# A change to a kernel

A Trainium2 kernel in Tile. Each change is traced through the code before it is run; then its result is given, and at the end why.

## The inputs

From the reference program:

~~~python
D_MODEL = 1024
BATCH = 1
SEQ = 256
DEPTH = 2
HEAD_DIM = 64
GDN_WIDTH = 3 * D_MODEL // 8
CONV_WIDTH = D_MODEL // 4
FOX_WIDTH = D_MODEL - GDN_WIDTH - CONV_WIDTH
MIX_WIDTH = GDN_WIDTH + CONV_WIDTH + FOX_WIDTH
GDN_HEADS = GDN_WIDTH // HEAD_DIM
FOX_HEADS = FOX_WIDTH // HEAD_DIM
GDN_SHORT_CONV = 4
GDN_CHUNK = 64
CONV_KERNEL = 31
FOX_BLOCK = 128
FFN_DENSE = ((8 * D_MODEL // 3 + 127) // 128) * 128
N_EXPERTS = 8
TOP_K = 2
FFN_EXPERT = 7 * D_MODEL // 2
MOE_BLOCK = 128
N_DENSE = (DEPTH + 1) // 2
N_MOE = DEPTH // 2
DEEPNORM_ALPHA = (2 * DEPTH) ** 0.25
DEEPNORM_BETA = (8 * DEPTH) ** -0.25
LN_EPS = 1e-5
NORM_EPS = 1e-6
IN_SIZES = (GDN_WIDTH, GDN_WIDTH, GDN_WIDTH, GDN_HEADS, GDN_HEADS, GDN_WIDTH,
            2 * CONV_WIDTH,
            FOX_WIDTH, FOX_WIDTH, FOX_WIDTH, FOX_HEADS)
IN_COLS = sum(IN_SIZES)
DEPTH_2 = 1
CHUNK = 64
Q_BLOCK = 128
A_HEADS = 8
A_HEAD_DIM = 64
A_WIDTH = A_HEADS * A_HEAD_DIM
IDX_HEADS = 4
IDX_DIM = 64
TOPK_MAX = 256
def setup_inputs(seed=0):
    out = dict(first_inputs(seed))
    for name, value in second_inputs(seed + 1).items():
        if name != "x":
            out[name + "_2"] = value
    return out
def setup_inputs(seed=0):
    import zlib
    import numpy as np
    out = dict(_drawn_inputs(seed))
    spreads = {}
    factors = {'gdn_norm_w': 3.026,
     'cnv_dw_b': 3.656,
     'cnv_ln_g': 3.473,
     'cnv_ln_b': 7.7,
     'ffn1_norm_2': 4.639,
     'mix_norm_2': 3.427,
     'a_q_gain_2': 8.0,
     'a_k_gain_2': 8.0,
     'ssm_lambda_re_2': 64.0,
     'ssm_lambda_im_2': 27.8,
     'ssm_log_dt_2': 30.232,
     'ssm_b_re_2': 39.816,
     'ssm_b_im_2': 40.448,
     'ssm_c_re_2': 40.36,
     'ssm_c_im_2': 39.4,
     'mem_norm_2': 8.0,
     'm_q_gain_2': 8.0,
     'm_k_gain_2': 8.0,
     'ffn2_norm_2': 7.118,
     'final_norm_2': 7.762,
     'rel_bias_2': 4.414}
    for name, (base, spread) in spreads.items():
        noise = np.random.default_rng([zlib.crc32(name.encode()), seed]).standard_normal(out[name].shape)
        drawn = base * np.exp(spread * noise) if base else spread * noise
        out[name] = jnp.asarray(drawn.astype(out[name].dtype))
    for name, factor in factors.items():
        out[name] = (out[name] * factor).astype(out[name].dtype)
    return out
~~~

## The kernel

This version passes the check below. Parts that the changes do not touch are left out, as marked.

~~~python
import math
from contextlib import ExitStack, contextmanager
import numpy as np
import concourse.bass as bass
import concourse.tile as tile
from concourse import mybir
F32 = mybir.dt.float32
F32R = mybir.dt.float32r
BF16 = mybir.dt.bfloat16
I32 = mybir.dt.int32
U32 = mybir.dt.uint32
AF = mybir.ActivationFunctionType
# ... lines 13 to 15 left out
P = 128
D = 1024
KC = D // P
# ... lines 19 to 23 left out
NE = 8
CONSTS = [("ident", 128), ("tri", 128), ("tri64", 128), ("one64", 128), ("mcaus", 128), ("iota", 128), ("strict", 128),
          ("anti", 128), ("one16", 128), ("id64", 64), ("mcaus64", 64), ("mstrict64", 64), ("low32", 32), ("id16", 16),
          ("in16", 4), ("even16", 2), ("even32", 2)]
def make_consts():
    i = np.arange(P)
    r, c = i[:, None], i[None, :]
    same = (r // 64) == (c // 64)
    out = {}
    out["ident"] = (r == c)
# ... lines 34 to 80 left out
class Net:
    def __init__(self, ctx, tc, A, dbg=None):
# ... lines 83 to 87 left out
        self.raw = E(tc.tile_pool(name="raw", bufs=4))
# ... lines 89 to 98 left out
        self.ident = self.C["ident"]
# ... lines 100 to 106 left out
        nc.vector.tensor_copy(self.identb, self.ident)
# ... lines 108 to 111 left out
        nc.vector.tensor_copy(self.pair.rearrange("k p (o d) -> k (p o) d", o=2), self.ident[:18, 0:6, None].to_broadcast([18, 6, 64]))
        self.unit = {}
        for n, v in (("m8", -8.0),):
            self.unit[n] = self.cp.tile([18, 18], F32R, name=f"unit_{n}")
            nc.vector.tensor_scalar(self.unit[n], self.ident[:18, :18], v, None, op0=ALU.mult)
# ... lines 117 to 131 left out
    def weights(self, src, n=2048):
        nc = self.nc
        raw = self.extra.pop(0) if self.extra else self.raw.tile([P, 2048], F32, name="raw")
        nc.sync.dma_start(raw[:, :n], src)
        parts = []
        for o in range(0, n, 1024):
            m = min(1024, n - o)
            wh = self.wp.tile([P, 1024], F32R, name="wh")
            nc.scalar.activation(wh[:, :m], raw[:, o:o + m], AF.Copy)
# ... lines 141 to 151 left out
        with self.tc.tile_pool(name="ps", bufs=1, space=bass.MemoryType.PSUM) as pool:
            self.pp, self.tags = pool, tags
            yield
    def ps(self, tag, name):
        return self.pp.tile([P, 512], F32, name=f"{tag}_{name}", tag=tag, bufs=self.tags[tag])
# ... lines 157 to 168 left out
    def proj_a(self, src, xT, tiles=2):
        xh, xl = xT
        parts = self.weights(src, 1024 * tiles)
        ps = self.ps("a", "pA").rearrange("p (t n) -> p t n", t=2)
# ... lines 173 to 178 left out
    def proj_b(self, src, xT, cols=256, nk=8):
        xh, xl = xT
        ps = self.ps("a", "pB").rearrange("p (t n) -> p t n", t=2)
# ... lines 182 to 193 left out
    def proj_s(self, tag, src, xT, cols, sb):
# ... lines 195 to 197 left out
        ps = self.ps("a", "pS")
        for k in range(8):
            self.mm3(ps[:cols, :T], wh[:, k, :], wl[:, k, :], xh[:, k, :], xl[:, k, :], k == 0, k == 7)
        self.nc.scalar.activation(sb, ps[:cols, :T], AF.Copy)
        ps = self.ps(tag, "pSt").rearrange("p (t n) -> p t n", t=2)
        for t in range(2):
            self.nc.tensor.transpose(ps[:, t, :cols], sb[:, t * P:t * P + P], self.ident[:cols, :cols])
        return ps[:, :, :cols]
    def split_t(self, tag, x, hl, kcs, gains=None, src0=0):
# ... lines 207 to 210 left out
        for b in range(0, len(kcs), step):
            sub = kcs[b:b + step]
            ps = self.ps(tag, "tr").rearrange("p (k t n) -> p k t n", k=2, t=2)
            for i, kc in enumerate(sub):
                for t in range(2):
                    o = (src0 + kc - kcs[0]) * P
                    nc.tensor.transpose(ps[:, i, t, :], x[:, t, o:o + P], self.ident)
            if gains is None:
                k0, n = sub[0], len(sub)
                src = ps[:, :n].rearrange("p k t n -> p k (t n)")
                nc.scalar.activation(hi[:, k0:k0 + n, :], src, AF.Copy)
                nc.vector.tensor_tensor(lo[:, k0:k0 + n, :], src, hi[:, k0:k0 + n, :].bitcast(F32), op=ALU.subtract)
            else:
                for i, kc in enumerate(sub):
                    src = ps[:, i].rearrange("p t n -> p (t n)")
                    g = gains[:, kc:kc + 1]
                    nc.scalar.activation(hi[:, kc, :], src, AF.Copy, scale=g)
                    nc.vector.scalar_tensor_tensor(lo[:, kc, :], src, g, hi[:, kc, :].bitcast(F32),
                                                   op0=ALU.mult, op1=ALU.subtract)
    def new_xT(self):
        return (self.ap.tile([P, 8, T], F32R, name="xTh"), self.ap.tile([P, 8, T], F32R, name="xTl"))
    def load_rows(self, t, name, r0, n):
        src = self.A[name]
        self.nc.gpsimd.dma_start(t[:, :n, :], bass.AP(tensor=src.tensor, offset=src.offset + r0 * D,
                                                     ap=[[0, P], [D, n], [1, D]]))
# ... lines 236 to 241 left out
        S = self.nc.scalar
        S.activation(t, src, AF.Exp, scale=-1.0)
        S.activation(t, t, AF.Ln, bias=self.bias(1.0))
        return S.activation(t, t, AF.Exp, scale=-1.0)
    def table(self, name, after=None):
# ... lines 247 to 251 left out
    def ffn(self, fp, s1, s3, s2, xT, evac, spare=iter(())):
# ... lines 253 to 255 left out
        def up(j):
# ... lines 257 to 263 left out
            nc.scalar.activation(hh, s, AF.Copy)
# ... lines 265 to 288 left out
    def mixer1(self, l, x, xT):
        nc, A, ident = self.nc, self.A, self.ident
        V, S, PE = nc.vector, nc.scalar, nc.tensor
# ... lines 292 to 294 left out
        def mm(out, lhsT, rhs, start=True, stop=True, **kw):
            PE.matmul(out, lhsT, rhs, start=bool(start), stop=bool(stop), skip_group_check=True, **kw)
# ... lines 297 to 301 left out
        ps = self.proj_s("g", wS[l], xT, 18, mp.tile([18, T], F32, name="projs", tag="rowf"))
# ... lines 303 to 306 left out
        S.activation(ay, ay, AF.Exp, scale=-1.0)
# ... lines 308 to 320 left out
        ps = self.ps("g", "cum").rearrange("p (t n) -> p t n", t=2)
# ... lines 322 to 332 left out
        rows = mp.tile([18, 2, T], F32R, name="rowsT")
        ps = self.ps("g", "rows")
        for t in range(2):
            PE.transpose(ps[:18, t * P:t * P + P], cum[:, t, 0:18], ident)
        S.activation(rowf, ps[:18, :T], AF.Copy)
        S.activation(rows[:, 0, :], ps[:18, :T], AF.Copy)
        V.tensor_tensor(rows[:, 1, :], rowf, rows[:, 0, :].bitcast(F32), op=ALU.subtract)
# ... lines 340 to 348 left out
        def conv4(out, ps, ct):
            w = cw[:, ct * 4:ct * 4 + 4]
            S.activation(out, ps, AF.Copy, scale=w[:, 3:4])
# ... lines 352 to 364 left out
        def decays(p):
            ps = self.ps("g", "eg")
            for i in range(2):
                mm(ps[:, :T], self.pair[:, p, :], rows[:, i, :], start=not i, stop=i)
            S.activation(EG[:, p, :], ps[:, :T], AF.Exp)
            for h in (2 * p, 2 * p + 1):
                pd = self.ps("g", "dec")[:, :T].rearrange("p (a t n) -> p a t n", a=2, t=2)
                for c in range(2):
                    for a in range(2):
                        row = 6 * a + h
                        mm(pd[half[c], a], ident[:18, row:row + 1].to_broadcast([18, 64]), rowv[:, :, half[c]],
# ... lines 376 to 380 left out
        def pair_front(p):
# ... lines 382 to 410 left out
            for i in range(2):
# ... lines 412 to 416 left out
                S.activation(lb[:, 4 * p + 2 * i:4 * p + 2 * i + 2].rearrange("p i r c -> p (i r c)"), pl, AF.Copy)
# ... lines 418 to 429 left out
        def invert32(p):
# ... lines 431 to 452 left out
            for q in (0, 64):
# ... lines 454 to 456 left out
                S.activation(x5[hi], px[hi], AF.Copy)
            yield
            pu = self.ps("g", "u64")[:, :P].rearrange("p (i n) -> p i n", i=4)
            for q in (0, 64):
# ... lines 461 to 463 left out
                S.activation(tu[lo, :, 32:64], pu[lo], AF.Copy)
            yield
        def token_k(p):
            kbg[p], kd[p] = (mp.tile([P, 2, P], F32, name=f"{n}{p}") for n in ("kbg", "kd"))
            ps = self.ps("g", "ktok")
            for t in range(2):
                PE.transpose(ps[:, t * P:t * P + P], kqs[p][:, 0, t * P:t * P + P], ident)
# ... lines 471 to 475 left out
        def value(ps, c):
# ... lines 477 to 482 left out
            for t in range(2):
                PE.transpose(ps[:, t * P:t * P + P], v[:, t * P:t * P + P], ident)
# ... lines 485 to 493 left out
        def solve(p):
# ... lines 495 to 505 left out
            S.activation(ut[:, :, p * P:p * P + P], pu[:, :T].rearrange("p (t n) -> p t n", t=2), AF.Copy)
            for c in range(2):
                S.activation(wT[:, p, :].rearrange("p (t n) -> p t n", t=2)[:, :, half[c]],
                             pw[c][:, :P].rearrange("p (t n) -> p t n", t=2), AF.Copy)
# ... lines 510 to 515 left out
        def spare(c):
            names = TILES_A[2 * c:2 * c + 2]
            ps = self.proj_a(wA[l, c][:, :1024 * len(names)], xT, tiles=len(names))
            for i, n in enumerate(names):
                if n[0] == "v":
                    value(ps[:, i, :], int(n[1]))
                else:
                    S.activation({"b": glu[:, 0:2], "a": glu[:, 2:4], "f": foxqk[:, 0:3], "g": foxqk[:, 3:6]}[n[0]][:, int(n[1]), :],
                                 ps[:, i, :], AF.Copy)
# ... lines 525 to 535 left out
        def fox():
# ... lines 537 to 540 left out
            S.activation(fv[:, :, 0:256], ps, AF.Copy)
            yield
            ps = self.proj_b(wB[l, 1], xT)
            S.activation(fv[:, :, 256:384], ps[:, :, 0:128], AF.Copy)
            S.activation(gate[:, :, 0:128], ps[:, :, 128:256], AF.Copy)
            yield
            for t in range(2):
# ... lines 548 to 550 left out
                pr = mp.tile([P, 6, T], F32, name="fp")
                for hs in ((0, 2), (1, 3), (4,), (5,)):
                    pl = self.ps("f", "fl").rearrange("p (i n) -> p i n", i=2)
                    for i, h in enumerate(hs):
                        for a in range(2):
                            mm(pl[:, i, :], self.unit["m8"][:, 12 + h:13 + h].to_broadcast([18, P]), rows[:, a, :],
# ... lines 557 to 570 left out
                for h0 in (0, 2, 4):
                    pt = self.ps("f", "fpt").rearrange("p (h s n) -> p h s n", h=2, s=2)
                    for i in range(2):
                        for tt in range(t + 1):
                            PE.transpose(pt[:, i, tt, :], pr[:, h0 + i, tt * P:tt * P + P], ident)
                    pT[h0] = mp.tile([P, 2, 2, P], F32, name="fpT", bufs=3)
                    S.activation(pT[h0][:, :, :t + 1, :], pt[:, :, :t + 1, :], AF.Copy)
# ... lines 578 to 595 left out
        def scan():
# ... lines 597 to 601 left out
            for j in range(4):
# ... lines 603 to 631 left out
                S.activation(o_sb[r, t, :], po[r, :384], AF.Copy)
# ... lines 633 to 671 left out
        def gates():
            gsg = late[3]
            ps = self.proj_b(wB[l, 2], xT)
            S.activation(gate[:, :, 128:384], ps, AF.Copy)
# ... lines 676 to 683 left out
        for c in range(2):
            g = msc[:, 3 + c:4 + c]
            S.activation(mT[0][:, 3 + c, :], cv[:, c, :], AF.Copy, scale=g)
# ... lines 687 to 711 left out
    def layer_norm_T(self, tag, r, st, rows, n=4, silu=False):
# ... lines 713 to 719 left out
        xT = self.new_xT()
        for h in range(2):
            s = slice(h * 512, h * 512 + 512)
            for t in range(2):
                nc.vector.scalar_tensor_tensor(r[:, t, s], r[:, t, s], mv[:, t, 0:1], rows[:, 0, s], op0=ALU.subtract, op1=ALU.mult)
                nc.vector.scalar_tensor_tensor(r[:, t, s], r[:, t, s], rs[:, t:t + 1], rows[:, 1, s], op0=ALU.mult, op1=ALU.add)
            self.split_t(tag, r, xT, range(4 * h, 4 * h + 4), src0=4 * h)
        return xT
    def layer_norm_x(self, r, st, rows):
        nc = self.nc
        mv, rs = self.ap.tile([P, 2, 2], F32, name="bnmv"), self.ap.tile([P, 2], F32, name="bnrs")
        self.table(LOGEXP, nc.scalar.activation(rs, st[:, :, 0, 0], AF.Copy))
# ... lines 732 to 734 left out
        for t in range(2):
            nc.vector.scalar_tensor_tensor(r[:, t, :], r[:, t, :], mv[:, t, 0:1], rows[:, 0, :], op0=ALU.subtract, op1=ALU.mult)
            nc.vector.scalar_tensor_tensor(r[:, t, :], r[:, t, :], rs[:, t:t + 1], rows[:, 1, :], op0=ALU.mult, op1=ALU.add)
        return r
    def to_T(self, tag, x):
        xT = self.new_xT()
# ... lines 741 to 744 left out
        r, st = x, self.new_stats()
        def evac(t, h, ps):
            s = slice(h * 512, h * 512 + 512)
            nc.vector.scalar_tensor_tensor(r[:, t, s], x[:, t, s], ALPHA, ps, op0=ALU.mult, op1=ALU.add)
            nc.vector.bn_stats(out=st[:, t, h, :], in_=r[:, t, s])
        self.ffn(fp, lambda j: A["ffn_w1"][j], lambda j: A["ffn_w3"][j], lambda j: A["ffn_w2"][j], xT, evac, spare)
        return r, st
    def moe(self, fp, x, xT):
        nc, A, ident = self.nc, self.A, self.ident
        V, S, PE = nc.vector, nc.scalar, nc.tensor
        ps = self.proj_s("t", A["router"], xT, NE, fp.tile([NE, T], F32, name="projs"))
        lg = fp.tile([P, 2, NE], F32, name="lg")
        V.tensor_copy(lg, ps)
        sel, gt = fp.tile([P, 2, NE], F32, name="sel"), fp.tile([P, 2, NE], F32, name="gt")
        iota = self.C["iota"]
        m8, f8, o2 = fp.tile([P, 2, 8], F32, name="m8"), fp.tile([P, 2, 2], F32, name="f8"), fp.tile([P, 2, 2, NE], F32, name="oh8")
        i8 = fp.tile([P, 2, 8], U32, name="i8")
        for t in range(2):
            V.max(out=m8[:, t, :], in_=lg[:, t, :])
            V.max_index(out=i8[:, t, :], in_max=m8[:, t, :], in_values=lg[:, t, :])
        V.tensor_copy(f8, i8[:, :, 0:2])
        V.tensor_tensor(o2, iota[:, None, None, :NE].to_broadcast([P, 2, 2, NE]), f8[:, :, :, None].to_broadcast([P, 2, 2, NE]), op=ALU.is_equal)
        V.tensor_tensor(sel, o2[:, :, 0], o2[:, :, 1], op=ALU.add)
        ps = self.ps("t", "pos").rearrange("p (t n) -> p t n", t=2)
        for t in range(2):
            if t:
                PE.matmul(ps[:, t, :NE], self.ones, sel[:, 0, :], start=True, stop=False, skip_group_check=True)
            PE.matmul(ps[:, t, :NE], self.C["strict"], sel[:, t, :], start=not t, stop=True, skip_group_check=True)
        pos = fp.tile([P, 2, NE], F32, name="pos")
        V.scalar_tensor_tensor(pos, ps[:, :, :NE], 1.0, sel, op0=ALU.add, op1=ALU.mult)
        V.tensor_scalar(pos, pos, -1.0, None, op0=ALU.add)
        xh, xl = fp.tile([P, 2, D], F32R, name="xtokh"), fp.tile([P, 2, D], F32R, name="xtokl")
        for t in range(2):
            S.activation(xh[:, t, :], x[:, t, :], AF.Copy)
            V.tensor_tensor(xl[:, t, :], x[:, t, :], xh[:, t, :].bitcast(F32), op=ALU.subtract)
        oh = fp.tile([P, 2, NE, P], F32R, name="oh")
        for e in range(NE):
            for t in range(2):
                V.tensor_scalar(oh[:, t, e, :], iota, pos[:, t, e:e + 1], None, op0=ALU.is_equal)
        def gather(e):
            g = (fp.tile([P, 8, 2 * P], F32R, name="xeh", bufs=2), fp.tile([P, 8, 2 * P], F32R, name="xel", bufs=2))
            for k in range(8):
                pg = self.ps("t", "gat").rearrange("p (a n) -> p a n", a=2)
                for a, src in enumerate((xh, xl)):
                    for t in range(2):
                        PE.matmul(pg[:, a, :], src[:, t, k * P:k * P + P], oh[:, t, e:e + 2, :],
                                  start=t == 0, stop=t == 1, skip_group_check=True)
                S.activation(g[0][:, k, :], pg[:, 0, :], AF.Copy)
                self.last = V.tensor_copy(g[1][:, k, :], pg[:, 1, :])
            return g
        def up(e, b, xe):
            o = slice((e % 2) * P, (e % 2) * P + P)
            pp = []
            for nm in ("moe_w1", "moe_w3"):
                ps = self.ps("a", "up")
                k0 = 0
                for c in range(2):
                    for wh, wl in self.weights(A[nm][e, b, c]):
                        for k in range(2):
                            s = slice(k * 512, k * 512 + 512)
                            self.mm3(ps, xe[0][:, k0, o], xe[1][:, k0, o], wh[:, s], wl[:, s], k0 == 0, k0 == 7)
                            k0 += 1
                pp.append(ps)
            s = fp.tile([P, 512], F32, name="mos", bufs=2)
            self.last = S.activation(s, pp[0], AF.Silu)
            V.tensor_tensor(s, s, pp[1], op=ALU.mult)
            return s
        def down(e, b, s, py):
            pt = self.ps("t", "hT")
            for i in range(4):
                PE.transpose(pt[:, i * P:i * P + P], s[:, i * P:i * P + P], ident)
            hh, hl = fp.tile([P, 4, P], F32R, name="moh", bufs=2), fp.tile([P, 4, P], F32R, name="mol", bufs=2)
            ptv = pt.rearrange("p (k n) -> p k n", k=4)
            S.activation(hh, ptv, AF.Copy)
            V.tensor_tensor(hl, ptv, hh.bitcast(F32), op=ALU.subtract)
            k = 0
            for c in range(2):
                for wh, wl in self.weights(A["moe_w2"][e, 2 * b + c]):
                    for h in range(2):
                        hs = slice(h * 512, h * 512 + 512)
# ... lines 825 to 831 stand in the diff
                V.tensor_tensor(yl[:, hs], py[h], yh[:, hs].bitcast(F32), op=ALU.subtract)
            for t in range(2):
                for h in range(2):
                    hs = slice(h * 512, h * 512 + 512)
                    pc = self.ps("t", "comb")
# ... lines 837 to 852 stand in the diff
        V.tensor_scalar(g[:, 2], g[:, 1], 1.0, None, op0=ALU.add)
        V.reciprocal(g[:, 2], g[:, 2])
        V.tensor_tensor(g[:, 3], g[:, 1], g[:, 2], op=ALU.mult)
        for t in range(2):
            V.tensor_scalar(gt[:, t, :], o2[:, t, 0], g[:, 2, t:t + 1], None, op0=ALU.mult)
            V.scalar_tensor_tensor(gt[:, t, :], o2[:, t, 1], g[:, 3, t:t + 1], gt[:, t, :], op0=ALU.mult, op1=ALU.add)
        acc = x
        with self.tc.issue_after(self.last.ins):
            V.tensor_scalar(acc, x, ALPHA, None, op0=ALU.mult)
        for e in range(NE):
            py = None
# ... lines 864 to 869 stand in the diff
                    if prev[1] == 6:
                        combine(prev[0], prev[3])
                if b == 0:
                    py = [self.ps("y", "y0"), self.ps("y", "y1")]
                prev = (e, b, s, py)
            if e % 2 and e + 1 < NE:
                xe = gather(e + 1)
        down(*prev)
        combine(prev[0], prev[3])
        pc = self.ps("t", "cnt")
        for t in range(2):
            PE.matmul(pc[:, :NE], self.ones, sel[:, t, :], start=t == 0, stop=t == 1)
        mxf, mxi = fp.tile([P, 1], F32, name="mxf"), fp.tile([P, 1], I32, name="mxi")
        V.tensor_reduce(mxf, pc[:, :NE], axis=AX.X, op=ALU.max)
        V.tensor_copy(mxi, mxf)
        most = nc.values_load(mxi[0:1, 0:1], min_val=0, max_val=T)
        with self.tc.If(most > P):
            ecur = fp.tile([P, 1], F32, name="ecur")
            V.memset(ecur, 0.0)
            with self.tc.For_i(0, NE, 1) as e:
                one = fp.tile([P, 2, NE], F32, name="one")
                V.tensor_scalar(one[:, 0, :], iota[:, :NE], ecur, None, op0=ALU.is_equal)
                V.tensor_scalar(ecur, ecur, 1.0, None, op0=ALU.add)
                pe, ge = fp.tile([P, 2], F32, name="pe"), fp.tile([P, 2], F32, name="ge")
                for dst, src in ((pe, pos), (ge, gt)):
                    for t in range(2):
                        V.tensor_tensor(one[:, 1, :], one[:, 0, :], src[:, t, :], op=ALU.mult)
                        V.tensor_reduce(dst[:, t:t + 1], one[:, 1, :], axis=AX.X, op=ALU.add)
                V.tensor_scalar(pe, pe, -float(P), None, op0=ALU.add)
                o2, oT2 = fp.tile([P, 2, P], F32, name="o2", tag="xel", bufs=2), fp.tile([P, 2, P], F32, name="oT2", tag="xel", bufs=2)
                pt, pg = self.ps("t", "o2"), self.ps("t", "g2")
                for t in range(2):
                    V.tensor_scalar(o2[:, t, :], iota, pe[:, t:t + 1], None, op0=ALU.is_equal)
                    PE.transpose(pt[:, t * P:t * P + P], o2[:, t, :], ident)
                    PE.matmul(pg[:, 0:1], o2[:, t, :], ge[:, t:t + 1], start=t == 0, stop=t == 1)
                V.tensor_copy(oT2, pt[:, :T].rearrange("p (t n) -> p t n", t=2))
                g2 = fp.tile([P, 1], F32, name="g2")
                V.tensor_copy(g2, pg[:, 0:1])
                x2 = fp.tile([P, 8, P], F32, name="x2", tag="xeh", bufs=2)
                for k in range(8):
                    pg = self.ps("t", "g2")
                    for i in range(4):
# ... lines 912 to 918 stand in the diff
                        ps = self.ps("a", "up2")
                        for c in range(2):
                            w = self.raw.tile([P, 2048], F32, name="raw")
                            nc.sync.dma_start(w, A[nm][bass.ds(e, 1), b, c].rearrange("o p n -> (o p) n"))
                            for k in range(4):
                                PE.matmul(ps, x2[:, 4 * c + k, :], w[:, k * 512:k * 512 + 512], start=c + k == 0, stop=c + k == 4)
                        pp.append(ps)
                    s2 = fp.tile([P, 512], F32, name="mos", bufs=2)
                    S.activation(s2, pp[0], AF.Silu)
                    V.tensor_tensor(s2, s2, pp[1], op=ALU.mult)
                    pt = self.ps("t", "hT2")
                    for i in range(4):
                        PE.transpose(pt[:, i * P:i * P + P], s2[:, i * P:i * P + P], ident)
                    h2 = fp.tile([P, 4, P], F32, name="h2", tag="moh", bufs=2)
                    V.tensor_copy(h2, pt.rearrange("p (k n) -> p k n", k=4))
                    for c in range(2):
                        w = self.raw.tile([P, 2048], F32, name="raw")
                        nc.sync.dma_start(w, A["moe_w2"][bass.ds(e, 1), 2 * b + c].rearrange("o p n -> (o p) n"))
                        for h in range(2):
                            py = self.ps("a", "y2")
                            hs = slice(h * 512, h * 512 + 512)
                            for k in range(2):
                                PE.matmul(py, h2[:, 2 * c + k, :], w[:, k * 1024 + h * 512:k * 1024 + h * 512 + 512], start=k == 0, stop=k == 1)
                            if b + c == 0:
                                V.tensor_scalar(y2[:, hs], py, g2, None, op0=ALU.mult)
                            else:
                                V.scalar_tensor_tensor(y2[:, hs], py, g2, y2[:, hs], op0=ALU.mult, op1=ALU.add)
                for t in range(2):
                    for h in range(2):
                        hs = slice(h * 512, h * 512 + 512)
                        py = self.ps("a", "y2")
                        PE.matmul(py, oT2[:, t, :], y2[:, hs], start=True, stop=True)
                        V.tensor_tensor(acc[:, t, hs], acc[:, t, hs], py, op=ALU.add)
        return acc
    def rms_T(self, tag, tp, x, gains, silu=False):
        nc = self.nc
        ss = tp.tile([P, 2], F32, name="rmss", bufs=2)
        xn = tp.tile([P, 2, D], F32, name="rmsx")
        for t in range(2):
            nc.scalar.activation(xn[:, t, :], x[:, t, :], AF.Square, accum_out=ss[:, t:t + 1])
        last = self.rsqrt(ss, ss, 1.0 / D, 1e-6)
        if silu:
            self.table(SILU, last)
        for t in range(2):
            nc.vector.tensor_scalar(xn[:, t, :], x[:, t, :], ss[:, t:t + 1], None, op0=ALU.mult)
        xT = self.new_xT()
        self.split_t(tag, xn, xT, range(8), gains=gains)
        return xT
    def ffn2(self, fp, i, x, final=None):
        A, nc = self.A, self.nc
        xT = self.rms_T("a", fp, x, self.col2(f"f{i}n"), silu=True)
        r = x
        def evac(t, h, ps):
            s = slice(h * 512, h * 512 + 512)
            nc.vector.scalar_tensor_tensor(r[:, t, s], ps, 0.5, x[:, t, s], op0=ALU.mult, op1=ALU.add)
        w, o = A[f"ffn{i}_in"], A[f"ffn{i}_out"]
        self.ffn(fp, lambda j: w[j], lambda j: w[11 + j], lambda j: o[j], xT, evac)
        return r
    def norm_heads(self, tp, ps, n, gain, out, tag="g"):
        nc = self.nc
        w = n * T
        pv = ps.rearrange("p c t -> p (c t)")
        sq = tp.tile([P, 512], F32, name="nhsq", bufs=2)
        last = nc.scalar.activation(sq[:, :w], pv, AF.Square)
        if tag == "a":
            self.table(LOGEXP, last)
        p2 = self.ps(tag, "nh")
        nc.tensor.matmul(p2[:, :w], self.C["one64"], sq[:, :w], start=True, stop=True)
        self.rsqrt(sq[:, :w], p2[:, :w], 1.0 / 64, 1e-6)
        nc.vector.scalar_tensor_tensor(out, pv, gain, sq[:, :w], op0=ALU.mult, op1=ALU.mult)
    def discretize(self):
        nc, A = self.nc, self.A
        V, S = nc.vector, nc.scalar
        self.p2 = self.cp.tile([P, N2], F32, name="p2")
        nc.gpsimd.dma_start(self.p2, A["pcol2"])
        c2 = self.col2
        self.mag = self.cp.tile([P, 8], F32, name="mag")
        def sm(name):
            return self.cp.tile([P, 8], F32, name=name)
        lr, li = c2("lre"), c2("lim")
# ... lines 999 to 1033 left out
    def prepare2(self, tp):
        nc, A, ident = self.nc, self.A, self.ident
        V, S, PE = nc.vector, nc.scalar, nc.tensor
# ... lines 1037 to 1042 left out
        mem, xn = tp.tile([P, 2, D], F32, name="mem"), tp.tile([P, D], F32, name="memsq")
        nc.gpsimd.dma_start(mem, A["mem"])
        ss = tp.tile([P, 2], F32, name="memss")
# ... lines 1046 to 1048 left out
        self.rsqrt(ss, ss, 1.0 / D, 1e-6)
# ... lines 1050 to 1052 left out
        mT = tuple(tp.tile([P, 8, T], F32R, name=f"memT{i}") for i in range(2))
# ... lines 1054 to 1056 left out
        ps = self.proj_a(A["mem_k"], mT)
        self.norm_heads(tp, ps, 2, c2("mkg"), self.mkT.rearrange("p c t -> p (c t)"), "a")
        yield
        ps = self.proj_b(A["mem_v"], mT)
        S.activation(self.mv, ps, AF.Copy)
        yield
        rb, bk = tp.tile([32, 8], F32, name="rb"), tp.tile([32, 512], F32, name="bk")
        nc.gpsimd.dma_start(rb, A["rel_bias"])
        nc.gpsimd.dma_start(bk, A["buckets"])
        ps = self.ps("a", "bv")
        PE.matmul(ps[:8, :], rb, bk, start=True, stop=True)
        bv = tp.tile([8, 512], F32, name="bv")
# ... lines 1069 to 1077 left out
        bb = tp.tile([P, 2, 8, 2, 16], F32, name="bb")
        V.memset(bb, 0.0)
        V.memset(self.cT, 0.0)
        t3, t4 = tp.tile([P, 8, 16], F32, name="t3s"), tp.tile([P, 8, 16], F32, name="t4s")
# ... lines 1082 to 1087 left out
        for i in range(2):
            for hf in range(2):
                ps = self.ps("a", "bbT")
                PE.transpose(ps[:, :P], bb[:, i, 4 * hf:4 * hf + 4].rearrange("p s g c -> p (s g c)"), ident)
# ... lines 1092 to 1098 left out
        tb = tp.tile([P, 2, 8, T], F32, name="tb")
# ... lines 1100 to 1104 left out
        e1, e2 = tp.tile([P, 8, P], F32, name="e1"), tp.tile([P, 8, P], F32, name="e2")
# ... lines 1106 to 1124 left out
    def mixer2(self, x):
        nc, A, ident = self.nc, self.A, self.ident
        V, S, PE = nc.vector, nc.scalar, nc.tensor
        mp, c2 = self.mp, self.col2
        xT = self.rms_T("g", mp, x, c2("mxn"))
        wA = A["w2_in_a"]
        half = (slice(0, 64), slice(64, 128))
        def mm(out, lhsT, rhs, start=True, stop=True, **kw):
            PE.matmul(out, lhsT, rhs, start=bool(start), stop=bool(stop), skip_group_check=True, **kw)
# ... lines 1134 to 1139 left out
        ps = self.proj_a(wA[2], xT)
        S.activation(us, ps, AF.Copy)
        ps = self.proj_a(wA[0], xT)
        S.activation(ki, ps[:, 0, :], AF.Copy)
        self.norm_heads(mp, ps[:, 1:2, :], 1, c2("akg"), ka)
        ps = self.proj_a(wA[1], xT)
        S.activation(qi, ps, AF.Copy)
        ps = self.proj_s("g", A["w2_in_s"], xT, 68, mp.tile([68, T], F32, name="projs"))
# ... lines 1148 to 1225 left out
        def split(tags, src, n):
            hl = tuple(mp.tile([P, n, T], F32R, name=f"{t}s", tag=t) for t in tags)
            S.activation(hl[0], src, AF.Copy)
            V.tensor_tensor(hl[1], src, hl[0].bitcast(F32), op=ALU.subtract)
            return hl
        def softmax(out, lgt, nh, scale):
# ... lines 1232 to 1238 left out
            for h in range(nh):
                last = S.activation(out[:, h, :], out[:, h, :], AF.Copy, scale=sx[:, 2, h:h + 1])
            return last
        om = mp.tile([P, 2, T], F32, name="om")
        def memory(t):
# ... lines 1244 to 1254 left out
            for o in range(2):
                pt = self.ps("g", "mpt")
                for i in range(2):
                    for m in range(2):
                        PE.transpose(pt[:, (2 * i + m) * P:(2 * i + m) * P + P], lgt[:, 2 * i + o, m * P:m * P + P], ident)
                pT = mp.tile([P, 4, P], F32, name="mpT", bufs=2)
                S.activation(pT, pt.rearrange("p (i n) -> p i n", i=4), AF.Copy)
# ... lines 1262 to 1268 left out
        def attend(t):
# ... lines 1270 to 1287 left out
            for m in range(t + 1):
                for h in range(0, 8, 4):
                    pt = self.ps("g", "apt").rearrange("p (h n) -> p h n", h=4)
                    for i in range(4):
                        PE.transpose(pt[:, i, :], bt[:, h + i, m * P:m * P + P], ident)
                    S.activation(pT[:, m, h:h + 4, :], pt, AF.Copy)
# ... lines 1294 to 1299 left out
            self.last2 = S.activation(oT[0][:, :, ts], pv, AF.Copy)
            V.tensor_tensor(oT[1][:, :, ts], pv, oT[0][:, :, ts].bitcast(F32), op=ALU.subtract)
            yield
        G = [mp.tile([P, 2, D], F32, name=f"gate{b}") for b in range(3)]
        def gates():
            for b in (2, 1, 0):
                for c in range(4):
                    ps = self.proj_b(A["w2_in_g"][4 * b + c], xT)
                    S.activation(G[b][:, :, c * 256:c * 256 + 256], ps, AF.Copy)
# ... lines 1309 to 1378 left out
    def finish(self, tp, x, out):
        nc = self.nc
        rows = tp.tile([P, 2, D], F32, name="rows")
        self.load_rows(rows, "fin", 0, 1)
        ss = tp.tile([P, 2], F32, name="rmss", bufs=2)
        y = tp.tile([P, 2, D], F32, name="rmsx")
        for t in range(2):
            nc.scalar.activation(y[:, t, :], x[:, t, :], AF.Square, accum_out=ss[:, t:t + 1])
            self.rsqrt(ss[:, t:t + 1], ss[:, t:t + 1], 1.0 / D, 1e-6)
            nc.vector.scalar_tensor_tensor(y[:, t, :], x[:, t, :], ss[:, t:t + 1], rows[:, 0, :], op0=ALU.mult, op1=ALU.mult)
# ... lines 1389 to 1413 left out
def pack_first(I):
    out = {"consts": make_consts()}
    w = I["w_in"]
    a = np.concatenate([w[:, :, W_IN_A], zeros(2, D, 128)], 2)
    out["w_in_a"] = pack_a(a)
    out["w_in_b"] = pack_b(w[:, :, W_IN_B])
    out["w_in_s"] = pack_b(w[:, :, W_IN_S], 18)[:, 0]
    out["w_out"] = pack_b(I["w_out"])
    cols = {}
    for l in range(2):
        cw = I["gdn_conv_w"][l]
        cw = np.concatenate([cw[:, 384:768], cw[:, 0:384], cw[:, 768:]], 1)
        rowp = np.concatenate([I["gdn_dt_bias"][l], zeros(6), I["fox_f_bias"][l], I["gdn_a_log"][l]])
        cols[f"rowp{l}"] = np.broadcast_to(rowp, (P, 24))
        cols[f"cw{l}"] = cw.reshape(4, 9, P).transpose(2, 1, 0).reshape(P, 36)
        cols[f"mix{l}"] = chan(I["mix_scale"][l], 8)
        cols[f"gnw{l}"] = np.concatenate([I["gdn_norm_w"][l]] * 2)[:, None]
        cols[f"dww{l}"] = I["cnv_dw_w"][l].reshape(31, 2, P).transpose(2, 1, 0).reshape(P, 62)
        cols[f"dwb{l}"] = chan(I["cnv_dw_b"][l], 2)
        cols[f"clg{l}"] = chan(I["cnv_ln_g"][l], 2)
        cols[f"clb{l}"] = chan(I["cnv_ln_b"][l], 2)
    out["pcol1"] = np.ascontiguousarray(np.concatenate([cols[n] for n, _ in PCOLS1], 1))
    out["ln_mix"] = np.concatenate([np.stack([I["ln_mix_g"][l], I["ln_mix_b"][l]]) for l in range(2)])
    out["ln_ffn"] = np.concatenate([np.stack([I["ln_ffn_g"][l], I["ln_ffn_b"][l]]) for l in range(2)])
    out["ffn_w1"] = pack_a(I["ffn_w1"][0])
    out["ffn_w3"] = pack_a(I["ffn_w3"][0])
    out["ffn_w2"] = pack_rows(I["ffn_w2"][0])
    out["router"] = pack_b(I["moe_router"][0], NE)[0]
    for n in ("moe_w1", "moe_w3"):
        w = I[n][0].reshape(NE, 2, 4, P, 7, 512).transpose(0, 4, 1, 3, 2, 5)
        out[n] = np.ascontiguousarray(w).reshape(NE, 7, 2, P, 2048)
    out["moe_w2"] = pack_rows(I["moe_w2"][0])
    return out
W2_A = [896 + i % 64 for i in range(128)] + [512 + i % 64 for i in range(128)] + list(range(640, 896))
W2_A += list(range(964, 1220)) + list(range(0, 512)) + list(range(1220, 1476))
W2_S = list(range(576, 640)) + list(range(960, 964))
def pack_second(I):
    out = {"limit": make_limit(), "buckets": make_buckets(), "rel_bias": I["rel_bias_2"]}
    w = I["w_in_2"][0]
    out["w2_in_a"] = pack_a(w[:, W2_A])
    out["w2_in_s"] = pack_b(w[:, W2_S], 68)[0]
    out["w2_in_g"] = pack_b(w[:, 1476:])
    out["mem"] = np.ascontiguousarray(I["mem_2"][0].reshape(2, P, D).transpose(1, 0, 2))
    out["mem_k"] = pack_a(I["w_mem_kv_2"][0][:, :256])[0]
    out["mem_v"] = pack_b(I["w_mem_kv_2"][0][:, 256:])[0]
    out["w_o_m"] = pack_rows(I["w_o_m_2"][0])
    out["w_o_a"] = pack_b(I["w_o_a_2"][0], 512)
    out["w_glu"] = np.concatenate([pack_rows(I["w_glu_2"][0][:, :D]), pack_rows(I["w_glu_2"][0][:, D:])])
    out["w2_out"] = pack_b(I["w_out_2"][0])
    for i in (1, 2):
        out[f"ffn{i}_in"] = pack_a(I[f"ffn{i}_w_in_2"][0])
        out[f"ffn{i}_out"] = pack_rows(I[f"ffn{i}_w_out_2"][0])
    out["fin"] = I["final_norm_2"]
    cols = {"f1n": chan(I["ffn1_norm_2"][0], 8), "f2n": chan(I["ffn2_norm_2"][0], 8),
            "mxn": chan(I["mix_norm_2"][0], 8), "men": chan(I["mem_norm_2"][0], 8), "sd": chan(I["ssm_d_2"][0], 2)}
    for n, m in (("aqg", "a_q_gain_2"), ("akg", "a_k_gain_2"), ("mqg", "m_q_gain_2"), ("mkg", "m_k_gain_2")):
        cols[n] = np.concatenate([I[m][0]] * 2)[:, None]
    cols["lre"], cols["lim"] = (chan(I[n][0].reshape(-1), 8) for n in ("ssm_lambda_re_2", "ssm_lambda_im_2"))
    cols["ldt"] = chan(np.repeat(I["ssm_log_dt_2"][0], 64), 8)
    for n, m in (("bre", "ssm_b_re_2"), ("bim", "ssm_b_im_2")):
        cols[n] = I[m][0].reshape(8, P, 16).transpose(1, 0, 2).reshape(P, 128)
    for n, m in (("cre", "ssm_c_re_2"), ("cim", "ssm_c_im_2")):
        cols[n] = I[m][0].transpose(0, 2, 1).reshape(8, P, 16).transpose(1, 0, 2).reshape(P, 128)
    out["pcol2"] = np.ascontiguousarray(np.concatenate([cols[n] for n, _ in PCOLS2], 1))
    return out
def build(tc, A, out):
    with ExitStack() as ctx:
        net = Net(ctx, tc, A)
        nc = tc.nc
        def pool(name):
            return tc.tile_pool(name=name, bufs=1)
        x = net.ap.tile([P, 2, D], F32, name="x")
        nc.sync.dma_start(x, A["x"])
        net.discretize()
        with net.banks(a=2, g=4, f=2), pool("mix0") as net.mp:
            r, st = net.mixer1(0, x, net.to_T("g", x))
        with net.banks(a=4, acc=4), pool("ffn0") as fp:
            rows = net.load_rows(fp.tile([P, 2, D], F32, name="rows"), "ln_mix", 0, 2)
            xT = net.layer_norm_T("a", r, st, rows, silu=True)
            r, st = net.residual_ffn1(fp, 0, r, xT, net.prepare2(fp))
        with net.banks(a=2, g=4, f=2), pool("mix1") as net.mp:
            rows = net.load_rows(net.mp.tile([P, 2, D], F32, name="rows", tag="lb"), "ln_ffn", 0, 2)
            xT = net.layer_norm_T("g", r, st, rows, 2)
            r, st = net.mixer1(1, r, xT)
# ... lines 1498 to 1505 stand in the diff
                    nc.vector.bn_stats(out=st[:, t, h, :], in_=r[:, t, h * 512:h * 512 + 512])
            x = net.layer_norm_x(r, st, rows)
        with net.banks(a=4, acc=4), pool("ffn1") as fp:
            x = net.ffn2(fp, 1, x)
        with net.banks(a=2, g=4, f=2), pool("mix2") as net.mp:
            x = net.mixer2(x)
        with net.banks(a=4, acc=4), pool("ffn2") as fp:
            x = net.ffn2(fp, 2, x)
            net.finish(fp, x, out)
def kernel(**inputs):
    import concourse.bacc as _bacc
    from concourse.bass_utils import run_bass_kernel_spmd as _run
    I = {k: np.asarray(v) for k, v in inputs.items()}
    arrays = {**pack_first(I), **pack_second(I)}
    arrays["x"] = np.ascontiguousarray(I["x"][0].reshape(2, P, D).transpose(1, 0, 2))
    nc = _bacc.Bacc("TRN2", target_bir_lowering=False, num_devices=1)
    feeds, A = {}, {}
    for name, a in arrays.items():
        a = np.ascontiguousarray(a)
        feeds[f"in_{name}_dram"] = a
        A[name] = nc.dram_tensor(f"in_{name}_dram", a.shape, mybir.dt.from_np(a.dtype), kind="ExternalInput").ap()
    out = nc.dram_tensor("out_0_dram", (1, T, D), F32, kind="ExternalOutput").ap()
    with tile.TileContext(nc, schedule_with_timeline_sim=True) as tc:
        build(tc, A, out)
    r = _run(nc, [feeds], core_ids=[0])
    return r.results[0]["out_0_dram"]
~~~

## The check

Each version is built for the chip and then run in the instruction-level simulator with its race detector on. The run must end, and the outputs must be finite and agree with the reference within bounds. A version can fail by a data race, a semaphore race, a deadlock, NaN or inf, wrong values, a read of memory that it has not written, or a refusal by the build. The simulator fills memory that was never written with NaN and refuses most reads of bytes that still belong to an earlier tile. Tile gives a tile its slot at its first write; tiles of one tag take their slots in the order in which the code first writes them, while other ready work may be reordered; a deadlock over slots is found when the kernel is built.

## Change 1, to the kernel above

~~~diff
--- before.py
+++ after.py
@@ -825,7 +825,7 @@
                         self.mm3(py[h], hh[:, k, :], hl[:, k, :], wh[:, hs], wl[:, hs], b == 0 and k == 0, b == 6 and k == 3)
                     k += 1
         def combine(e, py):
-            yh, yl = fp.tile([P, D], F32R, name="yh"), fp.tile([P, D], F32R, name="yl")
+            yh, yl = fp.tile([P, 2, D], F32R, name="y").rearrange("p a n -> a p n")
             for h in range(2):
                 hs = slice(h * 512, h * 512 + 512)
                 S.activation(yh[:, hs], py[h], AF.Copy)
@@ -837,16 +837,19 @@
                     PE.matmul(pc, ohT[:, e, t, :], yh[:, hs], start=True, stop=False)
                     PE.matmul(pc, ohT[:, e, t, :], yl[:, hs], start=False, stop=True)
                     V.scalar_tensor_tensor(acc[:, t, hs], pc, gt[:, t, e:e + 1], acc[:, t, hs], op0=ALU.mult, op1=ALU.add)
-        early = [fp.tile([P, 2048], F32, name=f"early_{t}", tag=t, bufs=n) for t, n in (("early", 1), ("xeh", 2), ("xel", 2))]
+        def places():
+            ohf = oh.bitcast(F32)
+            ohT = fp.tile([P, NE, 2, P], F32R, name="ohT")
+            for e in range(0, NE, 2):
+                pt = self.ps("t", "ohT").rearrange("p (e t n) -> p e t n", e=2, t=2)
+                for i in range(2):
+                    for t in range(2):
+                        PE.transpose(pt[:, i, t, :], ohf[:, t, e + i, :], ident)
+                S.activation(ohT[:, e:e + 2], pt, AF.Copy)
+            return ohT
+        early = [tp.tile([P, 2048], F32, name=f"early_{t}", tag=t, bufs=n)
+                 for tp, t, n in ((fp, "early", 1), (fp, "xeh", 2), (fp, "xel", 2), (fp, "y", 1), (fp, "ohT", 1), (fp, "rows", 1), (self.ap, "xTh", 1), (self.ap, "xTl", 1))]
         prev, xe = None, gather(0)
-        ohf = oh.bitcast(F32)
-        ohT = fp.tile([P, NE, 2, P], F32R, name="ohT")
-        for e in range(0, NE, 2):
-            pt = self.ps("t", "ohT").rearrange("p (e t n) -> p e t n", e=2, t=2)
-            for i in range(2):
-                for t in range(2):
-                    PE.transpose(pt[:, i, t, :], ohf[:, t, e + i, :], ident)
-            S.activation(ohT[:, e:e + 2], pt, AF.Copy)
         g = fp.tile([P, 4, 2], F32, name="g")
         V.tensor_tensor(g[:, 0], m8[:, :, 1], m8[:, :, 0], op=ALU.subtract)
         self.table(SILU, S.activation(g[:, 1], g[:, 0], AF.Exp))
@@ -864,6 +867,8 @@
             for b in range(7):
                 if (e, b) == (0, 1):
                     self.extra = early
+                if (e, b) == (0, 6):
+                    ohT = places()
                 s = up(e, b, xe)
                 if prev is not None:
                     down(*prev)
@@ -912,7 +917,7 @@
                         src = (xh, xl)[i // 2].bitcast(F32)
                         PE.matmul(pg[:, :P], src[:, i % 2, k * P:k * P + P], o2[:, i % 2, :], start=i == 0, stop=i == 3)
                     V.tensor_copy(x2[:, k, :], pg[:, :P])
-                y2 = fp.tile([P, D], F32, name="y2", tag="yh")
+                y2 = fp.tile([P, D], F32, name="y2", tag="y")
                 for b in range(7):
                     pp = []
                     for nm in ("moe_w1", "moe_w3"):
@@ -1498,8 +1503,8 @@
         with net.banks(a=4, y=2, t=2), pool("moe") as fp:
             rows = net.load_rows(fp.tile([P, 2, D], F32, name="rows"), "ln_mix", 2, 2)
             xT = net.layer_norm_T("t", r, st, rows)
+            r = net.moe(fp, r, xT)
             rows = net.load_rows(fp.tile([P, 2, D], F32, name="rows"), "ln_ffn", 2, 2)
-            r = net.moe(fp, r, xT)
             st = net.new_stats()
             for t in range(2):
                 for h in range(2):
~~~

### Trace

1. The diff, hunk by hunk.
 - `combine`: two tiles `yh`, `yl` ([P, D] F32R each) become the halves of one [P, 2, D] tile, tag "y".
 - The `ohT` block moves into `places()`, and its tag "ohT" is written later. It uses PSUM tag "t".
 - `early` grows from 3 tiles to 8, adding tags "y", "ohT", "rows" in `fp` and "xTh", "xTl" in `self.ap`.
 - `ohT = places()` runs at (e, b) == (0, 6), before `up`.
 - `y2` takes tag "y" instead of "yh".
 - In `build`, the `load_rows` of "ln_ffn" moves from before `net.moe` to after it.

2. Who pops which early tile? `self.extra = early` is set at (0, 1). `up(0,1)` calls `weights` for two names and two c, which is 4 pops: early, xeh, xel, y. Then `down(*prev)` with prev = (0, 0) calls `weights` twice: ohT, rows. `up(0,2)` calls it four times: xTh, xTl, then two tiles of `raw`. All 8 are written by `nc.sync.dma_start(raw[:, :n], src)` with n = 2048, so every column read by `raw[:, o:o + m]` was written. Nothing of the list stays unwritten, and the list is empty before (0, 3).

3. Tag "y", one slot. The first write is early_y in `up(0,1)`, and its readers are that call's split instructions. The next tile of the tag is `combine(0)`'s, which runs when prev[1] == 6, that is at (1, 0) after `down`. Later come combine(1) to combine(7), the last one after the loop, then `y2` in the If. Could a wait for the slot loop back? Each new tile needs only the previous tile's readers, and those stand earlier in code: splits, then the matmuls of `comb`. No cycle forms.

4. Tag "ohT", one slot. early_ohT is filled in the `down` for (0, 0), in trip (0, 1). `places()` writes the real tile at (0, 6), five trips later. Does `combine` read `ohT` before that? The first `combine` is in trip (1, 0). The name is assigned in `moe` itself, so the closure sees it, and the local `ohT` in `places` is returned. The loop e = 0, 2, 4, 6 fills pairs 0-1, 2-3, 4-5 and 6-7, so all 8 experts exist, t = 0 and 1 both. No unwritten part is read.

5. Operands of `places`. `oh` has its own tag and is still needed by `gather(2)`, `gather(4)` and `gather(6)`, so at (0, 6) its bytes are live and unchanged after the one-hot loop. The transposes write PSUM through `self.ps("t", "ohT")`: 2*2*128 fp32 = 512 columns, one 2 KiB bank. Tag "t" has two slots under `banks(a=4, y=2, t=2)`. The transposes do not accumulate over each other, and ScalarE evacuates each bank whole. The neighbours on "t" are `hT` tiles of `down`, each read by ScalarE and VectorE in the same call, so slots turn over. The "y" accumulators are in a separate PSUM tag; `first_mm` clears, as the Trainium skill's PSUM page says, only the bank it writes. An open sum in a y bank is therefore untouched.

6. Does the move change the ScalarE function? `S.activation(..., AF.Copy)` now runs between Silu calls. The Trainium skill on ScalarE activation tables says copy is filler in every set, so the values do not depend on the active set.

7. Tag "rows", one slot. The ln_mix rows are read in `layer_norm_T` before `net.moe`. early_rows is written in trip (0, 1). The ln_ffn rows are now requested after `net.moe`. Under the old order the ln_ffn tile would be written before early_rows and read in `layer_norm_x` after `moe`, so early_rows would wait on something far later. The move removes that: order ln_mix, early_rows, ln_ffn, each after the readers of the one before. `load_rows` fills both rows with n = 2 before `layer_norm_x` reads `rows[:, 0, :]` and `rows[:, 1, :]`.

8. Tags "xTh" and "xTl" in `self.ap`. `xT` reaches `moe(self, fp, x, xT)`, where the only reader is `self.proj_s("t", A["router"], xT, ...)`. The gathered operands come from `xh`, `xl`, which are the separate tags "xtokh", "xtokl". So the slot is free after the router matmuls, long before `up(0,2)`. The next `new_xT` is in `ffn2`, after the MoE phase. The size is 8*256*4 = 8192 bytes with T = 256, equal to 2048 fp32. The `bufs` of pool `ap` is in a left-out line; nothing printed contradicts the explicit 1.

9. Tags "xeh", "xel", two slots. `gather(0)` takes one each, the early pair the other. `gather(2)` comes after `up(1,6)`, when the early pair has been split, so the existing rotation is kept.

10. Legality of `yh, yl = ....rearrange("p a n -> a p n")`. The view has leading size 2; unpacking takes index 0 and index 1, each [P, D] with a partition step of one row of the tile and unit step inside. The Trainium skill on SBUF asks that partitions come from dim 0, and after the index is dropped that holds. `yh[:, hs]` with 512 columns is a normal matmul operand, and `bitcast(F32)` keeps 4 bytes. Whether the view type iterates is builder behaviour not printed; integer indexing itself is ordinary.

11. Values of combine. `yh` writes columns 0-1023, `yl` columns 1024-2047 of the one tile, so halves do not overlap. ScalarE writes yh, VectorE reads it and writes yl, TensorE reads both; these go through the one tracked tile.

12. Space. yh + yl were 4 KiB each and "y" is 8 KiB; `y2` at 4 KiB fits in it. ohT (8*2*128*4 = 8192 bytes), rows and xT keep their size. SBUF growth is zero.

13. Ordering of `acc`. `issue_after(self.last.ins)` still names the last VectorE copy of `gather(0)`, set before it; `places` does not set `self.last`. `x` is read into xh and xl earlier, and the overwrite by ALPHA remains ordered by tile dependence.

14. Weighing: the riskiest new access is the DMA into early_rows and early_xTh/xTl. It is closed by the moved `load_rows` and by the router being the sole reader of `xT`. The remaining doubt is the unpacking of a view. The forecast is a pass.

Verdict before the run: it passes the check (chance of passing: 85 in 100).

### Result

The version passed the check.

## Why change 1 passed

A near version deadlocked:

~~~text
DeadlockException: Deadlock detected!
Tile rows_15802 (needed by I-15803, InstDMACopy from kernel.py::234) is waiting for a slot of tag 'rows' (without tag= or offset=, a tile's tag is its name) of pool 'moe' (bufs=1); all of that tag's slots are held by early_rows_6661.
Tile early_ohT_6660 (needed by I-6952, InstDMACopy from kernel.py::135) is waiting for a slot of tag 'ohT' of pool 'moe' (bufs=1); all of that tag's slots are held by ohT_6722.
[cut]
~~~

From that version to this one:

~~~diff
--- before.py
+++ after.py
@@ -838,15 +838,17 @@
                     PE.matmul(pc, ohT[:, e, t, :], yl[:, hs], start=False, stop=True)
                     V.scalar_tensor_tensor(acc[:, t, hs], pc, gt[:, t, e:e + 1], acc[:, t, hs], op0=ALU.mult, op1=ALU.add)
+        def places():
+            ohf = oh.bitcast(F32)
+            ohT = fp.tile([P, NE, 2, P], F32R, name="ohT")
+            for e in range(0, NE, 2):
+                pt = self.ps("t", "ohT").rearrange("p (e t n) -> p e t n", e=2, t=2)
+                for i in range(2):
+                    for t in range(2):
+                        PE.transpose(pt[:, i, t, :], ohf[:, t, e + i, :], ident)
+                S.activation(ohT[:, e:e + 2], pt, AF.Copy)
+            return ohT
         early = [tp.tile([P, 2048], F32, name=f"early_{t}", tag=t, bufs=n)
                  for tp, t, n in ((fp, "early", 1), (fp, "xeh", 2), (fp, "xel", 2), (fp, "y", 1), (fp, "ohT", 1), (fp, "rows", 1), (self.ap, "xTh", 1), (self.ap, "xTl", 1))]
         prev, xe = None, gather(0)
-        ohf = oh.bitcast(F32)
-        ohT = fp.tile([P, NE, 2, P], F32R, name="ohT")
-        for e in range(0, NE, 2):
-            pt = self.ps("t", "ohT").rearrange("p (e t n) -> p e t n", e=2, t=2)
-            for i in range(2):
-                for t in range(2):
-                    PE.transpose(pt[:, i, t, :], ohf[:, t, e + i, :], ident)
-            S.activation(ohT[:, e:e + 2], pt, AF.Copy)
         g = fp.tile([P, 4, 2], F32, name="g")
         V.tensor_tensor(g[:, 0], m8[:, :, 1], m8[:, :, 0], op=ALU.subtract)
@@ -866,4 +868,6 @@
                 if (e, b) == (0, 1):
                     self.extra = early
+                if (e, b) == (0, 6):
+                    ohT = places()
                 s = up(e, b, xe)
                 if prev is not None:
~~~

The place that could break is tag "ohT", one slot in pool "moe", now shared by `early_ohT` and the real `ohT`. Tile fills a tag in the order in which the code first writes its tiles, and with one slot a later tile needs the earlier one released.

In the near version `ohT` was written before the expert loop and read by `combine` until `combine(prev[0], prev[3])` after the loop. `early_ohT` is popped by `down` in trip (0, 1), so it needed a slot held until reads that stand later in code and depend on that very `down`. That is a cycle. The message names it: early_ohT_6660 waits for 'ohT', held by ohT_6722. Its other line, rows_15802 waiting on early_rows_6661, is likely a consequence: the splits that would free early_rows write tiles of the tag `wh`, and tiles of one tag are first written in code order, here after those of the stuck early_ohT.

Here `ohT = places()` runs at `(e, b) == (0, 6)`. `early_ohT` is written and split in trip (0, 1), five trips earlier, so its slot is free. The first `combine` is in trip (1, 0), so the assignment precedes every read, and `oh` remains intact in its own tag. The deciding rule is the stated Tile slot order, with the message confirming the holder. The moved `load_rows` follows the same order for "rows"; undoing that move alone was not run.

On a chip. No chip run of this version is shown, and a pass in the simulator leaves that open.

The trace in hindsight. The forecast was right. Step 4 decided it: it puts the `early_ohT` fill at (0, 1), `places()` at (0, 6) and the first `combine` at (1, 0), an order that excludes the cycle. It tests only reads of unwritten data there, though, and does not say that the earlier placement would deadlock; step 14 then ranks rows and the xT tiles as the riskiest instead. Step 7 applies the same reasoning correctly to "rows". Step 8 rested on a left-out line for the `bufs` of `ap`, and step 10 left open whether the rearranged view unpacks; the pass settles both for the build and simulator.

To carry over. When a staging tile borrows the tag of a long-lived one-slot tile, check that the long-lived tile's first write comes after the staging tile's last read in code order and still before its own first reader, or that its last read comes before the staging tile's first write.
